# A change to a kernel

A Trainium2 kernel in Tile for eight cores. Each change is traced through the code before it is run; then its result is given, and at the end why.

## The inputs

From the reference program:

~~~python
D_MODEL = 1024
BATCH = 1
SEQ = 512
DEPTH = 1
GRID_W = 64
CTX_LEN = 256
MLA_HEADS = 8
QK_NOPE = 64
QK_ROPE = 32
QK_HEAD = QK_NOPE + QK_ROPE
V_HEAD = 64
Q_LORA = 256
KV_LORA = 128
AXIS_DIM = QK_ROPE // 2
ROPE_BASE = 10000.0
Q_BLOCK = 128
MLA_WIDTH = MLA_HEADS * V_HEAD
GMLP_GROUPS = 8
GMLP_GROUP_DIM = 64
GMLP_WIDTH = GMLP_GROUPS * GMLP_GROUP_DIM
CHUNK = 128
D_MIX = MLA_WIDTH + GMLP_WIDTH
KV_COLS = KV_LORA + QK_ROPE
Q_START = KV_COLS
U_START = KV_COLS + Q_LORA
V_START = U_START + GMLP_WIDTH
IN_COLS = V_START + GMLP_WIDTH
D_FF = 2816
N_MOD = 9
EPS = 1e-6
kernel_name = "hymba_mla_gmlp_macaron_dit_layer"
_drawn_inputs = setup_float32
def setup_float32(seed: int = 0) -> dict:
    key = jax.random.key(0)
    ks = jax.random.split(key, 26)
    f32 = jnp.float32
    def dense(k, shape, fan_in, gain=1.0):
        return jax.random.normal(k, shape, f32) * (gain * fan_in ** -0.5)
    def gain_vec(k, shape):
        return 1.0 + 0.02 * jax.random.normal(k, shape, f32)
    L = DEPTH
    return {
        "x": jax.random.normal(ks[0], (BATCH, SEQ, D_MODEL), f32),
        "c": jax.random.normal(ks[1], (BATCH, D_MODEL), f32),
        "ctx": jax.random.normal(ks[2], (BATCH, CTX_LEN, D_MODEL), f32),
        "c_ctx": jax.random.normal(ks[3], (D_MODEL,), f32),
        "w_ada": dense(ks[4], (L, D_MODEL, N_MOD * D_MODEL), D_MODEL, 0.5),
        "b_ada": 0.02 * jax.random.normal(ks[5], (L, N_MOD * D_MODEL), f32),
        "norm1_w": gain_vec(ks[6], (L, D_MODEL)),
        "ffn1_w1": dense(ks[7], (L, D_MODEL, D_FF), D_MODEL),
        "ffn1_w3": dense(ks[8], (L, D_MODEL, D_FF), D_MODEL),
        "ffn1_w2": dense(ks[9], (L, D_FF, D_MODEL), D_FF),
        "norm2_w": gain_vec(ks[10], (L, D_MODEL)),
        "w_in": dense(ks[11], (L, D_MODEL, IN_COLS), D_MODEL),
        "q_a_norm_w": gain_vec(ks[12], (L, Q_LORA)),
        "w_uq": dense(ks[13], (L, Q_LORA, MLA_HEADS * QK_HEAD), Q_LORA),
        "kv_a_norm_w": gain_vec(ks[14], (L, KV_LORA)),
        "w_ukv": dense(ks[15], (L, KV_LORA, MLA_HEADS * (QK_NOPE + V_HEAD)), KV_LORA),
        "q_norm_w": gain_vec(ks[16], (L, QK_HEAD)),
        "k_norm_w": gain_vec(ks[17], (L, QK_HEAD)),
        "v_norm_w": gain_vec(ks[18], (L, GMLP_GROUPS, GMLP_GROUP_DIM)),
        "w_s": dense(ks[19], (L, GMLP_GROUPS, CHUNK, CHUNK), CHUNK),
        "b_s": gain_vec(ks[20], (L, GMLP_GROUPS, CHUNK)),
        "w_out": dense(ks[21], (L, D_MIX, D_MODEL), D_MIX),
        "norm3_w": gain_vec(ks[22], (L, D_MODEL)),
        "ffn2_w1": dense(ks[23], (L, D_MODEL, D_FF), D_MODEL),
        "ffn2_w3": dense(ks[24], (L, D_MODEL, D_FF), D_MODEL),
        "ffn2_w2": dense(ks[25], (L, D_FF, D_MODEL), D_FF),
    }
def setup_float32(seed=0):
    import zlib
    import numpy as np
    out = dict(_drawn_inputs(seed))
    spreads = {}
    factors = {'ctx': 8.0,
     'c_ctx': 2.791,
     'b_ada': 2.837,
     'norm1_w': 8.0,
     'norm2_w': 8.0,
     'q_a_norm_w': 30.691,
     'w_uq': 2.962,
     'kv_a_norm_w': 35.809,
     'q_norm_w': 26.722,
     'k_norm_w': 30.375,
     'v_norm_w': 34.678,
     'b_s': 34.398,
     'norm3_w': 37.916}
    for name, (base, spread) in spreads.items():
        noise = np.random.default_rng([zlib.crc32(name.encode()), seed]).standard_normal(out[name].shape)
        drawn = base * np.exp(spread * noise) if base else spread * noise
        out[name] = __import__('jax').numpy.asarray(drawn.astype(out[name].dtype))
    for name, factor in factors.items():
        out[name] = (out[name] * factor).astype(out[name].dtype)
    return out
def setup_inputs():
    return {k: jnp.asarray(v).astype(jnp.bfloat16) for k, v in setup_float32(0).items()}
~~~

## The kernel

This version passes the check below. Parts that the changes do not touch are left out, as marked.

~~~python
import numpy as np
import concourse.bass as bass
from concourse import mybir
BF = mybir.dt.bfloat16
F32 = mybir.dt.float32
FH = mybir.dt.float16
I32 = mybir.dt.int32
ALU = mybir.AluOpType
ACT = mybir.ActivationFunctionType
X = mybir.AxisListType.X
RG = [list(range(8))]
EPS = 1e-6
GSC = 1.0 / 64
# ... lines 14 to 28 left out
def rope_tables():
    rows = np.repeat(np.arange(8, dtype=np.float32), 64)
    cols = np.tile(np.arange(64, dtype=np.float32), 8)
    inv = (10000.0 ** (-np.arange(0, 16, 2, dtype=np.float32) / 16)).astype(np.float32)
    ar, ac = rows[:, None] * inv, cols[:, None] * inv
    ang = np.concatenate([ar, ar, ac, ac], axis=-1)
    sign = np.array(([-1.0] * 8 + [1.0] * 8) * 2, dtype=np.float32)
    cs = np.concatenate([np.cos(ang), np.sin(ang) * sign], axis=-1).astype(np.float32)
    return np.ascontiguousarray(cs.reshape(4, 128, 64).transpose(1, 0, 2))
PERM = [8 + i for i in range(8)] + list(range(8)) + [24 + i for i in range(8)] + [16 + i for i in range(8)]
SWAP = ((0, 8), (8, 0), (16, 24), (24, 16))
MT = [(0, 128), (128, 128), (256, 96)]
def weave(main, *sides):
    for i, _ in enumerate(main):
        for start, g in sides:
            if i >= start:
                next(g, None)
def drain(*gens):
    live = list(gens)
    while live:
        live = [g for g in live if next(g, "end") != "end"]
def seq(*gens):
    for g in gens:
        yield from g
def kernel(tc, ins, outs):
    nc = tc.nc
    with tc.manual_schedule(), \
            tc.sbuf_pool(name="sb", bufs=1) as sb, \
            tc.tile_pool(name="wk", bufs=2) as wk, \
            tc.tile_pool(name="dr", bufs=1, space=bass.MemoryType.DRAM) as dr, \
            tc.tile_pool(name="ps", bufs=2, space=bass.MemoryType.PSUM) as ps:
        body(tc, nc, ins, outs[0], sb, wk, dr, ps)
def body(tc, nc, ins, out, sb, wk, dr, ps):
    V, S, T, P, Q = nc.vector, nc.scalar, nc.tensor, nc.gpsimd, nc.sync
# ... lines 63 to 73 stand in the diff
    rc2 = [mk(f"rc2_{c}", [128, 2, 8, 128]) for c in range(2)]
    rc3 = [mk(f"rc3_{c}", [128, 8, 128]) for c in range(4)]
    latA = [mk(f"latA{c}", [128, 2 if c == 0 else 4, 8, 32], FH) for c in range(3)]
    h2A = [mk(f"h2A{c}", [128, 8, 8, 32], FH) for c in range(2)]
    h3A = [mk(f"h3A{c}", [128, 8, 8, 32]) for c in range(2)]
    outS = [mk(f"outS{c}", [128, 1024]) for c in range(4)]
    shared = [mall1, mall2, *rc1, *rc2, *rc3, *latA, *h2A, *h3A, *outS]
    ccm = tc.collective(replica_groups=RG, shared_outs=[t[:] for t in shared], sems=len(shared))
    cc = ccm.__enter__()
    slot = {id(t): s for t, s in zip(shared, cc.sems)}
    def send(t, d, s, **kw):
        return cc.remote_dma_broadcast_einops(d, s, remote_sem=slot[id(t)], **kw)
# ... lines 86 to 98 stand in the diff
    wa2 = wk.tile([128, 8, 896], BF, tag="big", bufs=1, name="wa2")
    S.dma_start(out=wa1[:], in_=wada[:, :, 0:2048].rearrange("p k (r f) -> r p k f", r=8)[bass.ds(spid, 1)].rearrange("r p k f -> (r p) k f"))
    bada1 = mk("bada1", [1, 256])
    bada2 = mk("bada2", [1, 896])
    S.dma_start(out=bada1[:], in_=ins["b_ada"][:, 0:2048].rearrange("o (r f) -> r o f", r=8)[bass.ds(spid, 1)].rearrange("r o f -> (r o) f"))
    identf = mk("identf", [128, 128], F32)
    V.memset(identf[:], 1.0)
    P.affine_select(out=identf[:], in_=identf[:], compare_op=ALU.is_equal, fill=0.0, base=0, pattern=[[-1, 128]], channel_multiplier=1)
    xt = [mk(f"xt{c}", [128, 2, 1024]) for c in range(3)]
    xsrc = [ins["ctx"][0], ins["x"][0][0:256], ins["x"][0][256:512]]
# ... lines 109 to 114 stand in the diff
        if n < 2:
            q.dma_start(out=w, in_=ins[f"ffn{f}_w{(1, 3)[n]}"][0].rearrange("(k p) f -> p k f", p=128))
        else:
            w2d = ins[f"ffn{f}_w2"][0]
            q.dma_start(out=w[:, 0:2, :], in_=w2d[0:256].rearrange("(k p) d -> p k d", p=128))
            q.dma_start(out=w[0:96, 2, :], in_=w2d[256:352])
    ldw(Q, 1, 0)
    scr = dr.tile([16, 1], F32, name="scr")
    gates = [0]
    def hold(ap):
        i = gates[0]
        gates[0] += 1
        Q.dma_start(out=scr[i:i + 1, :], in_=ap)
    ident = mk("ident", [128, 128])
    V.tensor_copy(ident[:], identf[:])
    identh = mk("identh", [128, 128], FH)
    V.tensor_copy(identh[:], identf[:])
    ones = mk("ones", [128, 64], FH)
    V.memset(ones[:], 1.0)
    hilo = mk("hilo", [1, 2, 2])
    V.memset(hilo[:, :, 0:1], 1.0)
    V.memset(hilo[:, :, 1:2], 0.0)
    scf = mk("scf", [128, 2, 8], F32)
    sc = mk("sc", [128, 8, 2, 2])
    def rsqrt(hp, shape, tag):
        y = wk.tile(shape, F32, tag=tag + "y", name=tag + "y")
        a = wk.tile(shape, F32, tag=tag + "a", name=tag + "a")
        V.tensor_scalar(a[:].bitcast(I32), hp.bitcast(I32), 1, None, ALU.logical_shift_right)
        V.tensor_scalar(y[:].bitcast(I32), a[:].bitcast(I32), -1.0, float(0x5F3759DF - 0x400000), ALU.mult, ALU.add)
        for _ in range(2):
            V.tensor_tensor(a[:], y[:], y[:], ALU.mult)
            V.tensor_tensor(a[:], a[:], hp, ALU.mult)
# ... lines 147 to 159 stand in the diff
        pm = ms_ps([128, n, 2, 2])
        for i in range(n):
            for k in range(8):
                T.matmul(pm[:, i], w[:, k, i * 128:(i + 1) * 128], sc[:, k], start=(k == 0), stop=False)
            T.matmul(pm[:, i], b[:, i * 128:(i + 1) * 128], hilo[:], start=False, stop=True)
            if i % 3 == 2:
                yield
        V.tensor_reduce(dst[:], pm[:], X, ALU.add)
# ... lines 168 to 188 stand in the diff
        V.tensor_scalar(m[:], ss[:], 0.5 / 1024, 0.5 * EPS, ALU.mult, ALU.add)
        r = rsqrt(m[:], [128, 2], "pn")
        xn = xt[ch][:].bitcast(FH)
        for t in range(2):
            V.tensor_scalar(xn[:, t, :], xt[ch][:, t, :], r[:, t:t + 1], None, ALU.mult)
        return xn
    def pre_tr(xn, q):
        pt = ms_ps([128, 4, 256], FH)
        for c in range(4):
            for t in range(2):
                T.transpose(pt[:, c, t * 128:(t + 1) * 128], xn[:, t, (q * 4 + c) * 128:(q * 4 + c + 1) * 128], identh[:])
        return pt
    def pre_mod(ch, pt, q):
# ... lines 202 to 213 stand in the diff
            pt = pre_tr(xn, q)
            pre_mod(ch, pt, q)
            yield
    def part_out(lhs_list, w_list, dt, pt, n):
        pd = dn_ps()
        for j, (l, w) in enumerate(zip(lhs_list, w_list)):
            T.matmul(pd[:], l, w[:, n * 512:(n + 1) * 512], start=(j == 0), stop=(j == len(lhs_list) - 1))
        if n == 0:
            S.copy(pt[:, 0:512], pd[:])
        else:
            V.tensor_copy(pt[:, 512:1024], pd[:])
    def ffn(f, rhs, dst):
        w1, w3, w2 = w13[f - 1]
        dt = FH if f == 1 else BF
        gs = []
        for j, (m0, m) in enumerate(MT):
            pu = up_ps()
            for a, w in ((0, w1), (1, w3)):
# ... lines 232 to 240 stand in the diff
                                       pu[0:m, 1, :].rearrange("m (r t p) -> m t r p", t=2, r=8)[:, t], GSC if f == 1 else 1.0,
                                       s[0:m, :].rearrange("m (r t p) -> m t r p", t=2, r=8)[:, t], ALU.mult, ALU.mult)
            gs.append(g)
            held.append(s)
            yield
        inc = 0
        for t in range(2):
            pt = wk.tile([128, 1024], dt, tag="part", bufs=4, name="part")
            for n in range(2):
                part_out([g[0:m, t * 128:(t + 1) * 128] for g, (_, m) in zip(gs, MT)],
                         [w2[0:m, j, :] for j, (_, m) in enumerate(MT)], dt, pt, n)
                if n == 1:
                    buf, ap, last = dst(t)
                    inc += send(buf, ap, pt[:], **A2A)
                    if last:
                        arrive(buf, inc)
                        inc = 0
                yield
    def ffn1(ch):
        return ffn(1, lambda k: hT[ch][:, k, :], lambda t: (rc1[ch], rc1[ch][:, t], t == 1))
    def ffn2(qc):
        return ffn(2, lambda k: h3A[qc][:, :, k, :], lambda t: (rc3[2 * qc + t], rc3[2 * qc + t][:], True))
    ss0 = pre_sq(0)
    ldw(S, 1, 1)
    hold(mloc1[0:1, 0, 0:1])
    spq = Q.partition_id()
    ldx(1)
    ldw(Q, 1, 2)
    Q.dma_start(out=wa2[:], in_=wada[:, :, 2048:9216].rearrange("p k (r f) -> r p k f", r=8)[bass.ds(spq, 1)].rearrange("r p k f -> (r p) k f"))
    Q.dma_start(out=bada2[:], in_=ins["b_ada"][:, 2048:9216].rearrange("o (r f) -> r o f", r=8)[bass.ds(spq, 1)].rearrange("r o f -> (r o) f"))
    ldx(2)
    xres = mk("xres", [128, 6, 128])
    for j in range(6):
        v = (ins["ctx"][0] if j < 2 else ins["x"][0]).rearrange("(h r t p) (c e) -> h t r c p e", r=8, p=16, t=2, e=128)
        v = v[0 if j < 2 else j // 2 - 1, j % 2]
        Q.dma_start(out=xres[:, j, :], in_=v[bass.ds(spq, 1)].rearrange("r c p e -> (r c) p e"))
    bmt = nc.inline_tensor(np.kron(np.ones((8, 8), np.float32), np.eye(16, dtype=np.float32)), name="bmt")
    Bm = mk("Bm", [128, 128], F32)
# ... lines 279 to 285 stand in the diff
    weave(ffn1(0), (2, pr1))
    drain(pr1)
    hold(held[2][0:1, 0:1])
    win = ins["w_in"][0].rearrange("(k p) f -> p k f", p=128)
    wlat = mk("wlat", [128, 8, 416])
    Q.dma_start(out=wlat[:], in_=win[:, :, 0:416])
    wukv = mk("wukv", [128, 128])
    Q.dma_start(out=wukv[:], in_=ins["w_ukv"][0])
    wuq = mk("wuq", [128, 2, 96])
    Q.dma_start(out=wuq[:], in_=ins["w_uq"][0].rearrange("(k p) f -> p k f", p=128))
    nrm = mk("nrm", [128, 3])
    Q.dma_start(out=nrm[:, 0:1], in_=ins["kv_a_norm_w"].rearrange("o p -> p o"))
    Q.dma_start(out=nrm[:, 1:3], in_=ins["q_a_norm_w"].rearrange("o (k p) -> p (o k)", p=128))
    qkn = mk("qkn", [96, 2])
    Q.dma_start(out=qkn[:, 0:1], in_=ins["q_norm_w"].rearrange("o p -> p o"))
    Q.dma_start(out=qkn[:, 1:2], in_=ins["k_norm_w"].rearrange("o p -> p o"))
    qkw = mk("qkw", [128, 2, 32])
    Q.dma_start(out=qkw[:, 0, :], in_=ins["q_norm_w"][0:1, 64:96].to_broadcast([128, 32]))
    Q.dma_start(out=qkw[:, 1, :], in_=ins["k_norm_w"][0:1, 64:96].to_broadcast([128, 32]))
    ipn = np.zeros((32, 64), np.float32)
    ipn[np.arange(32), np.arange(32)] = 1
    ipn[np.array(PERM), 32 + np.arange(32)] = 1
    ipt = nc.inline_tensor(ipn, name="ipt")
    ipf = mk("ipf", [32, 64], F32)
    Q.dma_start(out=ipf[:], in_=ipt[:])
    cst = nc.inline_tensor(rope_tables(), name="ropetab")
    cs = mk("cs", [128, 4, 64], F32)
    Q.dma_start(out=cs[:], in_=cst[:])
    wuv = mk("wuv", [128, 8, 2, 64])
    win_uv = win[:, :, 416:1440].rearrange("p k (a r e) -> r p k a e", a=2, e=64)
    for a in range(2):
        Q.dma_start(out=wuv[:, :, a, :], in_=win_uv[bass.ds(spq, 1), :, :, a, :].rearrange("r p k e -> (r p) k e"))
    wv = mk("wv", [128, 64])
    Q.dma_start(out=wv[:], in_=ins["v_norm_w"][0].to_broadcast([128, 64]))
    bs = mk("bs", [128, 1])
    Q.dma_start(out=bs[:], in_=ins["b_s"][0].rearrange("o p -> p o"))
    wsn = mk("wsn", [128, 128])
    Q.dma_start(out=wsn[:], in_=ins["w_s"][0, 0])
    wo = mk("wo", [128, 1024])
# ... lines 325 to 349 stand in the diff
    h2 = [mk(f"h2_{c}", [128, 8, 32], FH) for c in range(3)]
    h3 = [mk(f"h3_{c}", [128, 8, 32]) for c in range(2)]
    def reduce8(recv, idt):
        pr = ms_ps([128, 2, 128])
# ... lines 354 to 387 stand in the diff
            for k in range(8):
                T.matmul(pl[0:m, i, :], wlat[:, k, o:o + m], h2[ch][:, k, :], start=(k == 0), stop=(k == 7))
        n = len(ms)
        V.tensor_copy(lats[ch][:, 0:n - 1, :], pl[:, 0:n - 1, :])
        V.tensor_copy(lats[ch][0:32, n - 1, :], pl[0:32, n - 1, :])
        arrive(latA[ch], send(latA[ch], latA[ch][:], lats[ch][:], repeat="R e m p -> S e m R p"))
        if ch:
            arrive(h2A[ch - 1], send(h2A[ch - 1], h2A[ch - 1][:], h2[ch][:], repeat="R e c p -> S e c R p"))
        yield
    for l in lats:
        P.memset(l[:], 0.0)
    ow0 = owner1(0)
    pr2 = pre(2)
    weave(ffn1(1), (0, seq(ada(7, wa2, bada2, mloc2, mall2), mods2(), ow0)), (1, pr2))
    drain(pr2)
    ip = mk("ip", [32, 64], FH)
    nrmf = mk("nrmf", [128, 3], F32)
    wukvn = mk("wukvn", [128, 128], FH)
    wuqn = mk("wuqn", [128, 2, 128], FH)
    qk96 = mk("qk96", [96, 2], F32)
    TQ = mk("TQ", [128, 4, 64], F32)
    TK = mk("TK", [128, 4, 64], F32)
    wvf = mk("wvf", [128, 64], F32)
    bsf = mk("bsf", [128, 1], F32)
# ... lines 412 to 418 stand in the diff
    def small():
# ... lines 420 to 449 stand in the diff
        nm = 4 if q else 2
        la = latA[ch][:].rearrange("e m r p -> e m (r p)")
        sq = wk.tile([128, 3, 256], BF, tag="sqL", name="sqL")
        S.activation(sq[:, 0:nm - 1, :], la[:, 0:nm - 1, :], ACT.Square)
        pk = ms_ps([128, 512])
        kv = pk[:, 0:256].rearrange("p (t f) -> p t f", t=2)
        pe = pk[:, 256:384].rearrange("p (t f) -> p t f", t=2)
        st = pk[:, 384:388].rearrange("p (j t) -> p j t", t=2)
        if q:
            pq = ms_ps([128, 512])
            qq = pq[:, 0:256].rearrange("p (t f) -> p t f", t=2)
        for t in range(2):
# ... lines 462 to 471 stand in the diff
        S.activation(s2[:, :, 0:64], kv[:, :, 0:64], ACT.Square)
        S.activation(s2[:, :, 64:96], pe[:, :, 0:32], ACT.Square)
        sm = wk.tile([128, 3, 2], F32, tag="sm", name="sm")
        V.tensor_reduce(sm[:, 0, :], s2[:, :, 0:64], X, ALU.add)
        V.tensor_reduce(sm[:, 1, :], s2[:, :, 64:96], X, ALU.add)
        if q:
            S.activation(s2[:, :, 96:192], qq[:, :, 0:96], ACT.Square)
            V.tensor_reduce(sm[:, 2, :], s2[:, :, 96:192], X, ALU.add)
        yield
        n = 4 if q else 3
        XX = wk.tile([128, 4, 2], F32, tag="XX", name="XX")
        e = wk.tile([128, 4, 2], F32, tag="XE", name="XE")
        u = XX[:, 2, :]
        V.tensor_scalar(u, st[:, 0, :], 0.5 / 128, 0.5 * EPS, ALU.mult, ALU.add)
        V.tensor_tensor(e[:, 0, :], sm[:, 1, :], u, ALU.mult)
        V.scalar_tensor_tensor(e[:, 0, :], sm[:, 0, :], 0.5, e[:, 0, :], ALU.mult, ALU.add)
        V.tensor_scalar(e[:, 1, :], u, EPS, None, ALU.mult)
        V.scalar_tensor_tensor(XX[:, 0, :], e[:, 0, :], 1.0 / 96, e[:, 1, :], ALU.mult, ALU.add)
        V.reciprocal(e[:, 2, :], u)
        V.scalar_tensor_tensor(XX[:, 1, :], XX[:, 0, :], 0.5, e[:, 2, :], ALU.mult, ALU.mult)
        if q:
            V.tensor_scalar(e[:, 3, :], st[:, 1, :], 0.5 * EPS / 256, 0.5 * EPS * EPS, ALU.mult, ALU.add)
            V.scalar_tensor_tensor(XX[:, 3, :], sm[:, 2, :], 0.5 / 96, e[:, 3, :], ALU.mult, ALU.add)
        Y = rsqrt(XX[:, 0:n, :], [128, n, 2], f"rh{n}")
        def sc2(i, w):
            return Y[:, i, :].unsqueeze(2).to_broadcast([128, 2, w])
        kt = wk.tile([128, 2, 96], FH, tag="kt", name="kt")
        V.tensor_tensor(kt[:, :, 0:64], kv[:, :, 0:64], sc2(0, 64), ALU.mult)
        t1 = wk.tile([128, 2, 64], F32, tag="t1", name="t1")
        if q:
            tk = TK[:, 2 * (ch - 1):2 * ch, :]
            V.tensor_tensor(t1[:], pe, tk, ALU.mult)
            V.tensor_tensor(t1[:, :, 0:32], t1[:, :, 0:32], t1[:, :, 32:64], ALU.add)
        else:
            V.tensor_tensor(t1[:, :, 0:32], pe[:, :, 0:32], qkw[:, 1, :].unsqueeze(1).to_broadcast([128, 2, 32]), ALU.mult)
        V.tensor_tensor(kt[:, :, 64:96], t1[:, :, 0:32], sc2(1, 32), ALU.mult)
        if q:
            qt = wk.tile([128, 2, 96], FH, tag="qt", name="qt")
            V.tensor_tensor(qt[:, :, 0:64], qq[:, :, 0:64], sc2(3, 64), ALU.mult)
            t2 = wk.tile([128, 2, 64], F32, tag="t2", name="t2")
            V.tensor_tensor(t2[:], qq[:, :, 64:128], TQ[:, 2 * (ch - 1):2 * ch, :], ALU.mult)
            V.tensor_tensor(t2[:, :, 0:32], t2[:, :, 0:32], t2[:, :, 32:64], ALU.add)
            V.tensor_tensor(qt[:, :, 64:96], t2[:, :, 0:32], sc2(3, 32), ALU.mult)
        yield
        pT = ms_ps([96, 2, 128], FH)
        for t in range(2):
            T.transpose(pT[:, t, :], kt[:, t, :], identh[:])
        S.activation(kT[0:96, ch * 256:(ch + 1) * 256], pT[:].rearrange("p t f -> p (t f)"), ACT.Copy, scale=qk96[:, 1:2])
        if q:
            pT2 = ms_ps([96, 2, 128], FH)
            for t in range(2):
                T.transpose(pT2[:, t, :], qt[:, t, :], identh[:])
            V.tensor_scalar(qT[0:96, (ch - 1) * 256:ch * 256], pT2[:].rearrange("p t f -> p (t f)"), qk96[:, 0:1], None, ALU.mult)
        V.tensor_tensor(vaug[:, 2 * ch:2 * ch + 2, 0:64], kv[:, :, 64:128], sc2(2, 64), ALU.mult)
        yield
    def gmlp(qc):
        ha = h2A[qc][:].rearrange("e c r p -> e c (r p)")
        pu = dn_ps()
        uv = pu[:, 0:256].rearrange("p (t f) -> p t f", t=2)
        for t in range(2):
            for k in range(8):
                T.matmul(uv[:, t, :], ha[:, k, t * 128:t * 128 + 128], wuv[:, k, :, :].rearrange("p a e -> p (a e)"), start=(k == 0), stop=(k == 7))
        ge = wk.tile([128, 2, 128], F32, tag="ge", name="ge")
        S.activation(ge[:], uv, ACT.Gelu_apprx_tanh)
        s2 = wk.tile([128, 2, 64], F32, tag="gs2", name="gs2")
        S.activation(s2[:], ge[:, :, 64:128], ACT.Square)
        yield
        sm = wk.tile([128, 2], F32, tag="gsm", name="gsm")
        V.tensor_reduce(sm[:], s2[:], X, ALU.add)
        V.tensor_scalar(sm[:], sm[:], 0.5 / 64, 0.5 * EPS, ALU.mult, ALU.add)
        r = rsqrt(sm[:], [128, 2], "rg")
        vn = wk.tile([128, 2, 64], BF, tag="vn", name="vn")
        for t in range(2):
            V.scalar_tensor_tensor(vn[:, t, :], ge[:, t, 64:128], r[:, t:t + 1], wvf[:], ALU.mult, ALU.mult)
        yield
        sp = pu[:, 256:384].rearrange("p (t f) -> p t f", t=2)
        for t in range(2):
            T.matmul(sp[:, t, :], wsT[:], vn[:, t, :], start=True, stop=True)
# ... lines 550 to 560 stand in the diff
                    big[:, 5632:8704].rearrange("p (k f) -> p k f", k=3)))
        for n in range(3):
            ldw(Q, 2, n)
            yield
    hold(x1[0][0:1, 0, 0:1])
    sm0, ow1 = seq(ow0, small(), head(0)), owner1(1)
    weave(ffn1(2), (0, sm0), (3, ow1))
# ... lines 568 to 574 stand in the diff
            i = 2 * qc + t
            p1 = up_ps()
            p1 = p1[:].rearrange("p a b -> p (a b)")
            T.matmul(p1, qT[0:96, i * 128:(i + 1) * 128], kT[0:96, 0:512], start=True, stop=True)
            V.tensor_reduce(mxs[:, i, 0:1], p1, X, ALU.max)
        yield
    def scores_new(qc):
        p2 = up_ps()
        for t in range(2):
            i = 2 * qc + t
            T.matmul(p2[:, t, :], qT[0:96, i * 128:(i + 1) * 128], kT[0:96, 512:768], start=True, stop=True)
        V.tensor_reduce(mxs[:, 2 * qc:2 * qc + 2, 1], p2[:], X, ALU.max)
        V.tensor_reduce(negm[:, 2 * qc:2 * qc + 2, 96:97], mxs[:, 2 * qc:2 * qc + 2, :], X, ALU.max, negate=True)
        pm = ms_ps([97, 2, 128])
        for t in range(2):
            T.matmul(pm[:, t, :], negm[:, 2 * qc + t, :], ident[:], start=True, stop=True)
        V.tensor_copy(qT[96:97, qc * 256:(qc + 1) * 256], pm[96:97].rearrange("p t f -> p (t f)"))
        yield
    def attn(qc):
        qs = slice(qc * 256, (qc + 1) * 256)
        pT = wk.tile([128, 6, 256], BF, tag="pT", name="pT")
        for j in range(3):
            pp = up_ps()
            for a in range(2):
                k = 2 * j + a
# ... lines 600 to 612 stand in the diff
            pt = wk.tile([128, 1024], BF, tag="part", bufs=4, name="part")
            for n in range(2):
                part_out([mixT[:, (2 * qc + t) * 128:(2 * qc + t + 1) * 128]], [wo[:]], BF, pt, n)
            inc += send(rc2[qc], rc2[qc][:, t], pt[:], **A2A)
        arrive(rc2[qc], inc)
        yield
    def owner2(qc):
# ... lines 620 to 637 stand in the diff
        ov = out[0].rearrange("(h r t p) d -> h t r p d", r=8, t=2, p=16)[qc, t]
        Q.dma_start(out=ov, in_=outS[i][:])
        yield
    drain(owner2(0), owner2(1))
    drain(ffn2(0))
    ow3 = seq(owner3(0), owner3(1))
    weave(ffn2(1), (4, ow3))
    drain(ow3)
    drain(owner3(2))
    drain(owner3(3))
    ccm.__exit__(None, None, None)
~~~

## The check

Each version is built for the chip and then run in the instruction-level simulator with its race detector on. The run must end, and the outputs must be finite and agree with the reference within bounds. A version can fail by a data race, a semaphore race, a deadlock, NaN or inf, wrong values, a read of memory that it has not written, or a refusal by the build. The simulator fills memory that was never written with NaN and refuses most reads of bytes that still belong to an earlier tile. Tile gives a tile its slot at its first write; tiles of one tag take their slots in the order in which the code first writes them, while other ready work may be reordered; a deadlock over slots is found when the kernel is built.

## Change 1, to the kernel above

~~~diff
--- before.py
+++ after.py
@@ -63,11 +63,11 @@
     def mk(name, shape, dt=BF):
         return sb.tile(shape, dt, name=name)
     def up_ps():
-        return ps.tile([128, 2, 256], F32, tag="up", bufs=2, name="up")
+        return ps.tile([128, 2, 256], F32, tag="up", bufs=3, name="up")
     def dn_ps():
         return ps.tile([128, 512], F32, tag="dn", bufs=2, name="dn")
     def ms_ps(shape, dt=F32):
-        return ps.tile(shape, dt, tag="ms", bufs=4, name="ms")
+        return ps.tile(shape, dt, tag="ms", bufs=3, name="ms")
     mall1 = mk("mall1", [128, 8, 2, 2], F32)
     mall2 = mk("mall2", [128, 8, 7, 2], F32)
     rc1 = [mk(f"rc1_{c}", [128, 2, 8, 128], FH) for c in range(3)]
@@ -86,13 +86,19 @@
     def arrive(t, n):
         cc.wait_inc(slot[id(t)], n, acquire=[t[:]])
     A2A = dict(rearrange="R (S p) (c e) -> S (c p) R e", sizes=dict(p=16, e=128))
-    vecs = mk("vecs", [40, 128])
-    def ldvec(i, n):
+    cvec = mk("cvec", [16, 128])
+    nvec = mk("nvec", [24, 128])
+    def ldvec(dst, i, n):
         a = ins[n]
         a = a.rearrange("(o d) -> o d", o=1) if len(a.shape) == 1 else a
-        Q.dma_start(out=vecs[i * 8:(i + 1) * 8, :], in_=a[0].rearrange("(t p) -> t p", p=128))
-    for i, n in enumerate(["c", "c_ctx", "norm1_w", "norm2_w", "norm3_w"]):
-        ldvec(i, n)
+        Q.dma_start(out=dst[i * 8:(i + 1) * 8, :], in_=a[0].rearrange("(t p) -> t p", p=128))
+    ldvec(cvec, 0, "c")
+    ldvec(cvec, 1, "c_ctx")
+    tiny = mk("tiny", [1, 2], F32)
+    V.memset(tiny[:], 0.0)
+    def preload(func):
+        S.activation(tiny[:, 1:2], tiny[:, 0:1], func)
+    preload(ACT.Silu)
     spid = S.partition_id()
     wada = ins["w_ada"][0].rearrange("(k p) f -> p k f", p=128)
     wa1 = mk("wa1", [128, 8, 256])
@@ -109,6 +115,8 @@
     def ldx(c):
         Q.dma_start(out=xt[c][:], in_=xsrc[c].rearrange("(t p) d -> p t d", p=128))
     ldx(0)
+    for i, n in enumerate(["norm1_w", "norm2_w", "norm3_w"]):
+        ldvec(nvec, i, n)
     w13 = [(mk("w1_1", [128, 8, 352])[:], mk("w3_1", [128, 8, 352])[:], mk("w2_1", [128, 3, 1024])[:])]
     def ldw(q, f, n):
         w = w13[f - 1][n]
@@ -147,13 +155,12 @@
             V.scalar_tensor_tensor(y[:], a[:], -1.5, y[:], ALU.add, ALU.mult)
         return y
     pv = ms_ps([128, 40], BF)
-    T.transpose(pv[:], vecs[:], ident[0:40, 0:40])
+    T.transpose(pv[:, 0:16], cvec[:], ident[0:16, 0:16])
     S.activation(scf[:], pv[:, 0:16].rearrange("p (v t) -> p v t", v=2), ACT.Silu)
     scv = sc[:].rearrange("p t v h -> p v t h")
     V.tensor_copy(scv[:, :, :, 0], scf[:])
     V.tensor_tensor(scv[:, :, :, 1], scf[:], scv[:, :, :, 0], ALU.subtract)
     nw = mk("nw", [128, 3, 8], F32)
-    V.tensor_copy(nw[:], pv[:, 16:40].rearrange("p (m t) -> p m t", m=3))
     mloc1 = mk("mloc1", [128, 2, 2], F32)
     mloc2 = mk("mloc2", [128, 7, 2], F32)
     def ada(n, w, b, dst, mall):
@@ -168,21 +175,28 @@
         arrive(mall, send(mall, mall[:].rearrange("p r m v -> p r (m v)"), dst[:].rearrange("p m v -> p (m v)"), repeat="R p f -> S p R f"))
         yield
     drain(ada(2, wa1, bada1, mloc1, mall1))
+    T.transpose(pv[:, 16:40], nvec[:], ident[0:24, 0:24])
+    V.tensor_copy(nw[:], pv[:, 16:40].rearrange("p (m t) -> p m t", m=3))
     A1 = mk("A1", [128, 8, 2], F32)
     B1 = mk("B1", [128, 8, 2], F32)
     def mod(mall, i):
         return mall[:].rearrange("p r m v -> p (r m) v")[:, i * 8:(i + 1) * 8, :]
-    def modA(A, B, mall, ish, isc, n):
-        V.scalar_tensor_tensor(A[:], mod(mall, isc), 1.0, nw[:, n, :].unsqueeze(2).to_broadcast([128, 8, 2]), ALU.add, ALU.mult)
-        V.tensor_copy(B[:], mod(mall, ish))
+    def warm(n):
+        w = up_ps()
+        for i in range(n):
+            T.matmul(w[:, 0, :], identh[:], hT[2][:, 0, :], start=True, stop=True)
     held = []
     hT = [mk(f"hT{c}", [128, 8, 256], FH) for c in range(3)]
     xns = {}
     def pre_sq(ch):
         ss = wk.tile([128, 2], F32, tag="pss", name="pss")
         junk = wk.tile([128, 1024], BF, tag="pjunk", bufs=1, name="pjunk")
-        for t in range(2):
-            S.activation(junk[:], xt[ch][:, t, :], ACT.Square, accum_out=ss[:, t:t + 1])
+        S.activation(junk[:], xt[ch][:, 0, :], ACT.Square, accum_out=ss[:, 0:1])
+        if ch == 0:
+            junk2 = wk.tile([128, 1024], BF, tag="part", bufs=4, name="junk2")
+            V.scalar_tensor_tensor(junk2[:], xt[ch][:, 1, :], 1.0, xt[ch][:, 1, :], ALU.mult, ALU.mult, accum_out=ss[:, 1:2])
+        else:
+            S.activation(junk[:], xt[ch][:, 1, :], ACT.Square, accum_out=ss[:, 1:2])
         return ss
     def pre_xn(ch, ss):
         m = wk.tile([128, 2], F32, tag="pm", name="pm")
@@ -202,12 +216,14 @@
         v = 1 if ch == 0 else 0
         for c in range(4):
             cc_ = q * 4 + c
-            if c % 2:
+            if q:
                 V.tensor_scalar(hT[ch][:, cc_, :], pt[:, c, :], A1[:, cc_, v:v + 1], B1[:, cc_, v:v + 1], ALU.mult, ALU.add)
             else:
                 S.activation(hT[ch][:, cc_, :], pt[:, c, :], ACT.Identity, bias=B1[:, cc_, v:v + 1], scale=A1[:, cc_, v:v + 1])
     def pre(ch):
         ss = pre_sq(ch)
+        yield
+        yield
         xn = pre_xn(ch, ss)
         yield
         for q in range(2):
@@ -232,9 +248,9 @@
                 for k in range(8):
                     T.matmul(pu[0:m, a, :], w[:, k, m0:m0 + m], rhs(k), start=(k == 0), stop=(k == 7))
                 if a == 0:
-                    s = wk.tile([128, 256], F32, tag="silu", bufs=2, name="silu")
-                    S.activation(s[0:m, :], pu[0:m, 0, :], ACT.Silu)
                     yield
+            s = wk.tile([128, 256], F32, tag="silu", bufs=2, name="silu")
+            S.activation(s[0:m, :], pu[0:m, 0, :], ACT.Silu)
             g = wk.tile([128, 256], dt, tag=f"g{j}", bufs=2, name=f"g{j}")
             for t in range(2):
                 V.scalar_tensor_tensor(g[0:m, t * 128:(t + 1) * 128].rearrange("m (r p) -> m r p", r=8),
@@ -279,7 +295,8 @@
     Q.dma_start(out=Bm[:], in_=bmt[:])
     xn0 = pre_xn(0, ss0)
     pts = [pre_tr(xn0, q) for q in range(2)]
-    modA(A1, B1, mall1, 0, 1, 0)
+    V.scalar_tensor_tensor(A1[:], mod(mall1, 1), 1.0, nw[:, 0, :].unsqueeze(2).to_broadcast([128, 8, 2]), ALU.add, ALU.mult)
+    V.tensor_copy(B1[:], mod(mall1, 0))
     for q in range(2):
         pre_mod(0, pts[q], q)
     pr1 = pre(1)
@@ -325,25 +342,31 @@
     wod = ins["w_out"][0].rearrange("(a r e) d -> r a e d", a=2, e=64)
     for a in range(2):
         Q.dma_start(out=wo[a * 64:(a + 1) * 64, :], in_=wod[bass.ds(spq, 1), a].rearrange("r e d -> (r e) d"))
-    A2, B2, A3, B3 = (mk(n, [128, 8, 2], F32) for n in ("A2", "B2", "A3", "B3"))
-    G = {n: mk(n, [128, 128], F32) for n in ("G1x", "G1c", "G5", "G8")}
-    def gate(i, v, mul, name):
-        pg = ms_ps([128, 128])
-        rep = wk.tile([128, 8, 16], F32, tag="rep", name="rep")
-        V.tensor_copy(rep[:], mod(mall2, i)[:, :, v:v + 1].to_broadcast([128, 8, 16]))
-        T.matmul(pg[:], rep[:].rearrange("e c p -> e (c p)"), identf[:], start=True, stop=True)
-        V.tensor_scalar(G[name][:], pg[:], mul, None, ALU.mult)
-    def bc2(g):
-        return G[g][:].unsqueeze(1).to_broadcast([128, 2, 128])
+    MN = ["G1c", "A2c", "B2c", "G1x", "A2x", "B2x", "G5", "A3", "B3", "G8"]
+    MG = mk("MG", [128, 12, 128], F32)
+    CM = mk("CM", [128, 12, 8], F32)
     def mods2():
-        gate(0, 1, 0.5 / GSC, "G1c")
-        gate(0, 0, 0.5 / GSC, "G1x")
-        modA(A2, B2, mall2, 1, 2, 1)
-        yield
-        modA(A3, B3, mall2, 4, 5, 2)
-        gate(3, 0, 1.0, "G5")
-        gate(6, 0, 0.5, "G8")
-        yield
+        for i, (kind, m, v, a) in enumerate([("g", 0, 1, 0.5 / GSC), ("a", 2, 1, 1), ("b", 1, 1, 1.0), ("g", 0, 0, 0.5 / GSC), ("a", 2, 0, 1), ("b", 1, 0, 1.0),
+                                             ("g", 3, 0, 1.0), ("a", 5, 0, 2), ("b", 4, 0, 1.0), ("g", 6, 0, 0.5)]):
+            src = mod(mall2, m)[:, :, v]
+            if kind == "a":
+                V.scalar_tensor_tensor(CM[:, i, :], src, 1.0, nw[:, a, :], ALU.add, ALU.mult)
+            else:
+                V.tensor_scalar(CM[:, i, :], src, a, None, ALU.mult)
+        yield
+        for b, n in enumerate((4, 4, 2)):
+            rep = wk.tile([128, 4, 8, 16], F32, tag="part", bufs=4, name="rep")
+            P.tensor_copy(rep[:, 0:n].rearrange("e i c p -> e (i c) p"), CM[:, 4 * b:4 * b + n, :].rearrange("e i c -> e (i c)").unsqueeze(2).to_broadcast([128, 8 * n, 16]))
+            yield
+            pg = ms_ps([128, 4, 128])
+            for i in range(n):
+                T.matmul(pg[:, i, :], rep[:, i].rearrange("e c p -> e (c p)"), identf[:], start=True, stop=True)
+            S.copy(MG[:, 4 * b:4 * b + n, :], pg[:, 0:n, :])
+        yield
+    def M(n):
+        return MG[:, MN.index(n), :]
+    def bc2(n):
+        return M(n).unsqueeze(1).to_broadcast([128, 2, 128])
     lats = [mk(f"lat{c}", [128, 2 if c == 0 else 4, 32], FH) for c in range(3)]
     x1 = [mk(f"x1_{c}", [128, 2, 128], F32) for c in range(3)]
     x2 = [mk(f"x2_{c}", [128, 2, 128], F32) for c in range(2)]
@@ -354,34 +377,34 @@
         for r in range(8):
             T.matmul(pr[:], idt[:], recv[:, :, r, :], start=(r == 0), stop=(r == 7))
         return pr
-    def norm_T(x, A, B, v, dst):
+    def norm_T(x, A, B, dst, dt, idt):
         ss = wk.tile([128, 2], F32, tag="ss", name="ss")
         junk = wk.tile([128, 128], BF, tag="junk", name="junk")
         for t in range(2):
             S.activation(junk[:], x[:, t, :], ACT.Square, accum_out=ss[:, t:t + 1])
+        xa = wk.tile([128, 2, 128], F32, tag="xa", name="xa")
+        V.tensor_tensor(xa[:], x, bc2(A), ALU.mult)
         yield
         pst = ms_ps([128, 2])
         T.matmul(pst[:], Bm[:], ss[:], start=True, stop=True)
         m = wk.tile([128, 2], F32, tag="m", name="m")
         V.tensor_scalar(m[:], pst[:], 0.5 / 1024, 0.5 * EPS, ALU.mult, ALU.add)
         r = rsqrt(m[:], [128, 2], "rn")
-        hn = wk.tile([128, 2, 128], FH, tag="hn", name="hn")
-        V.tensor_tensor(hn[:], x, r[:].unsqueeze(2).to_broadcast([128, 2, 128]), ALU.mult)
-        yield
-        pt = ms_ps([128, 2, 8, 16], FH)
-        for t in range(2):
-            T.transpose(pt[:, t].rearrange("e c p -> e (c p)"), hn[:, t, :], identh[:])
-        tmp = wk.tile([128, 2, 8, 16], F32, tag="ntmp", name="ntmp")
-        for t in range(2):
-            V.tensor_tensor(tmp[:, t], pt[:, t], A[:, :, v].unsqueeze(2).to_broadcast([128, 8, 16]), ALU.mult)
-            V.tensor_tensor(dst.rearrange("e c (t p) -> e t c p", t=2)[:, t], tmp[:, t], B[:, :, v].unsqueeze(2).to_broadcast([128, 8, 16]), ALU.add)
+        hn = wk.tile([128, 2, 128], dt, tag="hn", name="hn")
+        for t in range(2):
+            V.scalar_tensor_tensor(hn[:, t, :], xa[:, t, :], r[:, t:t + 1], M(B), ALU.mult, ALU.add)
+        yield
+        pt = ms_ps([128, 2, 8, 16], dt)
+        for t in range(2):
+            T.transpose(pt[:, t].rearrange("e c p -> e (c p)"), hn[:, t, :], idt[:])
+        S.copy(dst.rearrange("e c (t p) -> e t c p", t=2), pt[:])
         yield
     def owner1(ch):
-        v = 1 if ch == 0 else 0
+        v = "c" if ch == 0 else "x"
         pr = reduce8(rc1[ch], identh)
-        V.tensor_tensor(x1[ch][:], pr[:], bc2("G1c" if v else "G1x"), ALU.mult)
+        V.tensor_tensor(x1[ch][:], pr[:], bc2("G1" + v), ALU.mult)
         V.tensor_tensor(x1[ch][:], x1[ch][:], xres[:, 2 * ch:2 * ch + 2, :], ALU.add)
-        yield from norm_T(x1[ch][:], A2, B2, v, h2[ch][:])
+        yield from norm_T(x1[ch][:], "A2" + v, "B2" + v, h2[ch][:], FH, identh)
         ms = [(0, 128)] + ([] if ch == 0 else [(160, 128), (288, 128)]) + [(128, 32)]
         pl = ms_ps([128, 4, 32])
         for i, (o, m) in enumerate(ms):
@@ -412,7 +435,7 @@
     wsT = mk("wsT", [128, 128])
     kT = mk("kT", [97, 768], FH)
     qT = mk("qT", [97, 512], FH)
-    vaug = mk("vaug", [128, 6, 128])
+    vaug = mk("vaug", [128, 6, 65])
     mixT = mk("mixT", [128, 512])
     negm = mk("negm", [128, 4, 97])
     sgp = mk("sgp", [128, 4, 128])
@@ -420,30 +443,29 @@
         P.memset(kT[96:97, :], 1.0)
         P.memset(vaug[:], 1.0)
         P.memset(negm[:], 0.0)
-        P.memset(sgp[:], 0.0)
-        V.tensor_copy(ip[:], ipf[:])
-        V.tensor_copy(nrmf[:], nrm[:])
-        V.tensor_scalar(wukvn[:], wukv[:], nrmf[:, 0:1], None, ALU.mult)
-        V.memset(qk96[:], 1.0)
-        V.tensor_copy(qk96[0:64, :], qkn[0:64, :])
-        V.tensor_scalar(qk96[:, 0:1], qk96[:, 0:1], float(96 ** -0.5), None, ALU.mult)
+        P.tensor_copy(ip[:], ipf[:])
+        P.tensor_copy(nrmf[:], nrm[:])
+        P.tensor_scalar(wukvn[:], wukv[:], nrmf[:, 0:1], None, ALU.mult)
+        P.memset(qk96[:], 1.0)
+        P.tensor_copy(qk96[0:64, :], qkn[0:64, :])
+        P.tensor_scalar(qk96[:, 0:1], qk96[:, 0:1], float(96 ** -0.5), None, ALU.mult)
         yield
         for k in range(2):
-            V.tensor_scalar(wuqn[:, k, 0:96], wuq[:, k, :], nrmf[:, k + 1:k + 2], None, ALU.mult)
+            P.tensor_scalar(wuqn[:, k, 0:96], wuq[:, k, :], nrmf[:, k + 1:k + 2], None, ALU.mult)
         for (d, s) in SWAP:
-            V.tensor_copy(wuqn[:, :, 96 + d:104 + d], wuqn[:, :, 64 + s:72 + s])
+            P.tensor_copy(wuqn[:, :, 96 + d:104 + d], wuqn[:, :, 64 + s:72 + s])
         for i, tb in ((1, TK), (0, TQ)):
             wp = mk(f"wp{i}", [128, 64], F32)
-            V.tensor_copy(wp[:, 0:32], qkw[:, i, :])
+            P.tensor_copy(wp[:, 0:32], qkw[:, i, :])
             for (d, s) in SWAP:
-                V.tensor_copy(wp[:, 32 + d:40 + d], qkw[:, i, s:s + 8])
-            V.tensor_tensor(tb[:], cs[:], wp[:].unsqueeze(1).to_broadcast([128, 4, 64]), ALU.mult)
-        yield
-        V.tensor_copy(wvf[:], wv[:])
-        V.tensor_copy(bsf[:], bs[:])
+                P.tensor_copy(wp[:, 32 + d:40 + d], qkw[:, i, s:s + 8])
+            P.tensor_tensor(tb[:], cs[:], wp[:].unsqueeze(1).to_broadcast([128, 4, 64]), ALU.mult)
+        yield
+        P.tensor_copy(wvf[:], wv[:])
+        P.tensor_copy(bsf[:], bs[:])
         pw = ms_ps([128, 128], BF)
         T.transpose(pw[:], wsn[:], ident[:])
-        V.tensor_copy(wsT[:], pw[:])
+        S.copy(wsT[:], pw[:])
         yield
     def head(ch):
         q = ch > 0
@@ -462,10 +484,13 @@
             sl = slice(t * 128, t * 128 + 128)
             T.matmul(kv[:, t, :], la[:, 0, sl], wukvn[:], start=True, stop=True)
             T.matmul(pe[:, t, :], la[0:32, nm - 1, sl], ip[:], start=True, stop=True)
-            T.matmul(st[:, 0, t:t + 1], sq[:, 0, sl], ones[:, 0:1], start=True, stop=True)
             if q:
                 for k in range(2):
                     T.matmul(qq[:, t, :], la[:, 1 + k, sl], wuqn[:, k, :], start=(k == 0), stop=(k == 1))
+        for t in range(2):
+            sl = slice(t * 128, t * 128 + 128)
+            T.matmul(st[:, 0, t:t + 1], sq[:, 0, sl], ones[:, 0:1], start=True, stop=True)
+            if q:
                 for k in range(2):
                     T.matmul(st[:, 1, t:t + 1], sq[:, 1 + k, sl], ones[:, 0:1], start=(k == 0), stop=(k == 1))
         s2 = wk.tile([128, 2, 192], F32, tag="s2", name="s2")
@@ -550,11 +575,6 @@
         for t in range(2):
             V.scalar_tensor_tensor(sgp[:, 2 * qc + t, 64:128], sp[:, t, :], bsf[:], ge[:, t, 0:64], ALU.add, ALU.mult)
         yield
-        pT = ms_ps([128, 2, 128], BF)
-        for t in range(2):
-            T.transpose(pT[:, t, :], sgp[:, 2 * qc + t, :], ident[:])
-        V.tensor_copy(mixT[64:128, qc * 256:(qc + 1) * 256].rearrange("m (t r p) -> m r t p", t=2, r=8), pT[64:128].rearrange("m a (r t p) -> m (a r) t p", r=4, t=2))
-        yield
     def ffn2_loads():
         big = wk.tile([128, 8704], BF, tag="big", bufs=1, name="big2")
         w13.append((big[:, 0:2816].rearrange("p (k f) -> p k f", k=8), big[:, 2816:5632].rearrange("p (k f) -> p k f", k=8),
@@ -568,7 +588,10 @@
     drain(sm0, ow1)
     hold(x1[1][0:1, 0, 0:1])
     drain(ffn2_loads())
-    drain(owner1(2), head(1), gmlp(0))
+    preload(ACT.Gelu_apprx_tanh)
+    drain(head(1))
+    drain(owner1(2))
+    drain(gmlp(0))
     mxs = wk.tile([128, 4, 2], F32, tag="mxs", bufs=1, name="mxs")
     def scores_old(qc):
         for t in range(2):
@@ -600,13 +623,19 @@
                 T.matmul(pp[:, a, :], kT[:, k * 128:(k + 1) * 128], qT[:, qs], start=True, stop=True)
             S.activation(pT[:, 2 * j:2 * j + 2, :], pp[:], ACT.Exp)
             yield
-        po = ms_ps([128, 256])
-        for k in range(6):
-            T.matmul(po[:], vaug[:, k, :], pT[:, k, :], start=(k == 0), stop=(k == 5))
-        rs = wk.tile([64, 256], F32, tag="rs", name="rs")
-        V.reciprocal(rs[:], po[64:128, :])
-        V.tensor_tensor(mixT[0:64, qs].rearrange("m (t r p) -> m r t p", t=2, r=8), po[0:64, :].rearrange("m (r t p) -> m r t p", t=2, r=8),
-                        rs[:].rearrange("m (r t p) -> m r t p", t=2, r=8), ALU.mult)
+        po = ms_ps([128, 2, 65])
+        for t in range(2):
+            for k in range(6):
+                T.matmul(po[:, t, :], pT[:, k, t * 128:(t + 1) * 128], vaug[:, k, :], start=(k == 0), stop=(k == 5))
+        rs = wk.tile([128, 2], F32, tag="rs", name="rs")
+        V.reciprocal(rs[:], po[:, :, 64])
+        for t in range(2):
+            V.tensor_scalar(sgp[:, 2 * qc + t, 0:64], po[:, t, 0:64], rs[:, t:t + 1], None, ALU.mult)
+        yield
+        pm = ms_ps([128, 2, 128], BF)
+        for t in range(2):
+            T.transpose(pm[:, t, :], sgp[:, 2 * qc + t, :], ident[:])
+        V.tensor_copy(mixT[:, qs].rearrange("m (t r p) -> m r t p", t=2, r=8), pm[:].rearrange("m a (r t p) -> m (a r) t p", r=4, t=2))
         yield
         inc = 0
         for t in range(2):
@@ -620,18 +649,26 @@
         pr = reduce8(rc2[qc], ident)
         V.tensor_tensor(x2[qc][:], pr[:], bc2("G5"), ALU.mult)
         V.tensor_tensor(x2[qc][:], x2[qc][:], x1[qc + 1][:], ALU.add)
-        yield from norm_T(x2[qc][:], A3, B3, 0, h3[qc][:])
+        yield from norm_T(x2[qc][:], "A3", "B3", h3[qc][:], BF, ident)
         arrive(h3A[qc], send(h3A[qc], h3A[qc][:].rearrange("e r c p -> e r (c p)"), h3[qc][:].rearrange("e c p -> e (c p)"), repeat="R p f -> S p R f"))
         yield
-    drain(head(2), gmlp(1), scores_old(0))
-    drain(seq(scores_new(0), attn(0)), seq(scores_old(1), scores_new(1), attn(1)))
+    drain(scores_old(0))
+    h2g, g1g = head(2), gmlp(1)
+    next(h2g)
+    next(g1g)
+    preload(ACT.Exp)
+    drain(h2g)
+    drain(scores_new(0))
+    drain(g1g)
+    drain(attn(0), seq(scores_old(1), scores_new(1), attn(1)))
+    preload(ACT.Silu)
     def owner3(i):
         qc, t = i // 2, i % 2
         pr = ms_ps([128, 128])
         for r in range(8):
             T.matmul(pr[:], ident[:], rc3[i][:, r, :], start=(r == 0), stop=(r == 7))
         o = wk.tile([128, 128], F32, tag="o", name="o")
-        V.tensor_tensor(o[:], pr[:], G["G8"][:], ALU.mult)
+        V.tensor_tensor(o[:], pr[:], M("G8"), ALU.mult)
         ob = wk.tile([128, 128], BF, tag="ob", name="ob")
         V.tensor_tensor(ob[:], o[:], x2[qc][:, t, :], ALU.add)
         arrive(outS[i], send(outS[i], outS[i][:].rearrange("q (c e) -> q c e", c=8), ob[:], repeat="R (c p) e -> S (R p) c e", sizes=dict(p=16, e=128)))
~~~

### Trace

1. Hunks in the diff's order.
 - PSUM tags: `up` 2 to 3 buffers, `ms` 4 to 3, `dn` stays 2.
 - `vecs` splits into `cvec` [16,128] and `nvec` [24,128]; `tiny` and `preload` are new.
 - The `nvec` loads follow `ldx(0)`; the norm transpose follows `ada(2)`, so `pv` lives longer.
 - `modA` goes; `warm` is defined.
 - `pre_sq(0)` squares one half on `V` into `junk2`, tag `part`. `pre_mod` changes engine choice; `pre` gains two yields.
 - The Silu moves after both matmul runs.
 - `mods2` fills `CM`, `rep` (tag `part`) and `MG`; `norm_T` modulates before its transpose.
 - `vaug` becomes [128,6,65]; the `sgp` memset goes; `small` moves to `P`.
 - `head` reorders the `st` matmuls. `gmlp` loses its transpose; `attn` puts queries on partitions and transposes `sgp`.
 - Driver order changes; `G` becomes `M`.

2. PSUM total: 3 + 2 + 3 = 8 banks of 2 KiB. The largest tiles are 512 fp32 per partition (`pg` [128,4,128], `pk` [128,512]). This equals the eight banks per partition the Trainium skill's PSUM page gives.

3. SBUF growth: `MG` 6144 + `CM` 384 replace four gates of 512 and four vectors of 64, so +4224 bytes. `nvec` adds 256 and `tiny` a little. Removed: `rep` 2×512, about 2×1024 for `rs`, and 1536−780 for `vaug`. `xa` replaces `ntmp` at equal size. The net is below 1 KiB.

4. Does `pv` held across `ada(2)` starve `ms`? `pv` takes one slot and `pm` a second. The second transpose writes columns 16 to 39, the copy to `nw` ends `pv`, then two `pts` tiles come: at most three live. The input `nvec[:]` is [24,128], the identity 24×24, the output [128,24]. `ldvec(nvec, i, n)` fills rows 0 to 23 with i = 0, 1, 2; `cvec` rows 0 to 15 come from `c` and `c_ctx`. The column offset is 32 bytes, an even count, so each 2-byte pair is an aligned word. The first transpose's bytes were consumed by `scf` and are not rewritten.

5. Does `head` with q fit three `ms` slots? `pk` and `pq` live across yields, `pT` is third, `pT2` fourth. `pk` is still needed by the `vaug` write that follows `pT2`. Strict rotation would give `pT2` the slot of `pk` and stop. But slots come from a free pool, and the last reads of `pq` (`qt`, `t2`) precede `pT`, so `pq`'s slot is free before `pT2`. The old interleaving of `owner1(2)` with `head(1)` rules rotation out as well: order pr, pk, pq, pst, pt, pT would have put `pT` on live `pk`. With `drain(head(1))` alone nothing else competes. In the `ffn1(2)` weave, `head(0)` holds only `pk`, and `ow1`'s tiles die within their steps.

6. `mods2`: the list has ten entries, batches (4,4,2) cover 0–3, 4–7, 8–9, matching `MN`. Values against the old calls: A2 from scale 2 with `nw` 1, shift 1; A3 from scale 5 with `nw` 2, shift 4; gates 0, 3, 6 with the same multipliers. `rep` is 4·8·16·4 = 2048 bytes, the size of a `part` tile. For n = 2 only `rep[:,0:2]` and `pg[:,0:2]` are written and read. Each matmul gives out[(c p), e] = CM[e, c], the layout of `x`. `P` touches only SBUF here.

7. Is `MG` ready for `owner1(0)`? In the `ffn1(1)` weave the sequence needs three `ada` steps and five `mods2` steps, eight of ten main steps, and `seq` orders `ow0` after them regardless. Slots of `part`: `junk2` dies after one `V` instruction, a `rep` spans one yield until its matmuls, and the two parts per `ffn` free on their earlier-issued sends. Four slots leave no cycle.

8. `norm_T`: xa = x·A, then (xa·r)+B with r as a [128,1] pointer, algebraically the old order. Transpose types agree (`FH` with `identh`, `BF` with `ident`). `S.copy` maps [e,t,c,p] to `dst` as "e t c p", 2×8×16 on both sides.

9. `pre_sq(0)`: `V` computes (x·1)·x with `accum_out=ss[:, 1:2]`. The two engines write different columns of fp32 `ss`. The printed lines do not show how this instruction's accumulator combines elements; a sum is needed, and the Trainium skill describes accumulator outputs without naming this instruction's reduction. That is a residual risk. The later in-place rewrite through `xn` is after it on `V`, a tracked overlap.

10. Is any `sgp` byte read unwritten without the memset? `attn(qc)` transposes slots 2qc and 2qc+1. Columns 64–127 come from `gmlp(qc)`: `drain(gmlp(0))` and `drain(g1g)` both precede `attn`. Columns 0–63 come from `V.tensor_scalar(sgp[...,0:64]...)` just before. All 128 columns are covered.

11. `attn`: lhsT is `pT[:, k, 128 columns]`, rhs `vaug[:, k, :]`, giving [128,65]. The t = 0 group finishes before t = 1 starts; per the skill's PSUM page the second start clears bits, not data, and t = 0 never accumulates again. Column 64 keeps the memset 1.0 since `head` writes only 0:64, so `po[:, :, 64]` is the denominator. The copy to `mixT` uses the permutation `gmlp` used, now on 128 partitions.

12. `head`'s `st` groups: per t, `st[:,0,t]` closes before `st[:,1,t]` runs k = 0, 1 consecutively; `qq` is in another bank. No open group is cut.

13. `small` on `P`: all operands are SBUF, and `pw` goes out through `S.copy`. The swaps cover columns 96–127 of `wuqn`. Pool instructions read rows of their own partitions, so the skill's warning about reading partitions another core wrote does not bite.

14. Driver: `scores_new(0)` needs keys 512–767 from `h2g`, which is drained first. `g1g` holds one `dn` bank until drained, with no other `dn` user between. `preload` reads `tiny`, fully set by `V.memset`. `warm` is never called, so its early read of `hT[2]` does not occur.

15. Weighing: no certain fault was found. The riskiest new access is the full-width transpose of un-memset `sgp`, closed by `drain(g1g)` and the `attn` write. Left over are the accumulator form in step 9 and the tighter `ms` pool. The forecast is a pass.

Verdict before the run: it passes the check (chance of passing: 83 in 100).

### Result

The version read memory that it had not written, or went out of bounds.

~~~text
concourse.bass_interp.WorkerFailure: Worker process crashed during simulation: 1 (exit code 1), 2 (exit code 1), 3 (exit code 1), 4 (exit code 1), 5 (exit code 1), 6 (exit code 1), 7 (exit code 1), 8 (exit code 1)
Worker 1 raised RuntimeError: Attempt to read data for sbuf tensor latA0_118 (id: 17) accessed memory that's uninitialized
(The other workers' errors are in this exception's `raised`, and on stderr.)
~~~

## Trying a fix

Worker 1's head(0) read `latA0`, and nothing had written it. `ffn1(1)` yields ten times. Its temporary `seq(ada(7, ...), mods2(), ow0)` now spends three yields in `ada` and five, formerly two, in `mods2`, so `ow0` advances only twice, to the second yield of `norm_T`. When `weave` returns, the unnamed `seq` is destroyed; Python closes it and, through `yield from`, closes `ow0`. The later `seq(ow0, small(), head(0))` gets nothing, so the transpose, latent matmuls, send and `arrive(latA[ch], ...)` are never traced. The longer `mods2` set this off. A repair can keep the suspended chain alive. Naming the whole chain `ow0` does so without touching the new batches, and the existing `sm0` resumes it. The other partly run sides already have names.

~~~diff
--- before.py
+++ after.py
@@ -420,7 +420,7 @@
     for l in lats:
         P.memset(l[:], 0.0)
-    ow0 = owner1(0)
+    ow0 = seq(ada(7, wa2, bada2, mloc2, mall2), mods2(), owner1(0))
     pr2 = pre(2)
-    weave(ffn1(1), (0, seq(ada(7, wa2, bada2, mloc2, mall2), mods2(), ow0)), (1, pr2))
+    weave(ffn1(1), (0, ow0), (1, pr2))
     drain(pr2)
     ip = mk("ip", [32, 64], FH)
~~~

The named chain survives the weave, and `sm0` traces its last two steps, including the `latA0` send, before `small` and `head(0)`. `x1[0]` is already written before `hold`. `head(0)` now begins at index 5 of `ffn1(2)`, beside `owner1(1)`; its `pk` plus short-lived tiles fit three `ms` slots from a free pool. No space is added. Hidden so far: the output values, the `accum_out` form and everything after `head(0)`, but those parts read sound. Chance of passing: 88 in 100.

The patched version passed the check.

The run confirms that naming the chain is enough, and that nothing it had hidden, the outputs included, breaks the check; the patched version was not run on a chip. The patch cures the fault. It adds no wait and keeps the longer `mods2` with its batches. The last part of `owner1(0)` is emitted during `ffn1(2)`, as ten advances against twelve steps require. The printed code shows no second place to mend.

## Why change 1 failed

The deciding rule is Python's: a generator suspended in `yield from g` closes `g` when it is itself destroyed. Before the change the side needed 3 + 2 + 4 = 9 advances of the ten on offer, so `ow0` had ended when its wrapper was dropped; now it needs 12. By the code a chip would also be harmed: context keys and values would come from bytes that nobody sent (not run).

The trace in hindsight. Step 7 went wrong. It counted "eight of ten main steps, and `seq` orders `ow0` after them regardless". It stopped before adding the 4 yields of `owner1(0)` and never asked what happens to an unfinished part. A pass needed `sm0` to continue a suspended `ow0`, which the trace did not check.

The printed lines show otherwise: the outer `seq(...)` is a temporary argument, and no `drain` follows for it, although `pr2` gets one. Following `latA[0]` to its single send would have exposed the gap.

The risk left over in step 9, the accumulator form, stands in the patched version and did not break the check there. The `ms` pool of step 5 is also unchanged there.

To carry over. When a change adds yields to a generator woven against a fixed number of main steps, recount both totals. If the side can outlast the weave, check that something still refers to the outermost generator and runs it to its end: a discarded `yield from` wrapper closes the inner generator that later code means to resume.
